# Pooling the per-unit query, score and sample-state buffers under one shared tag, and re-staging the recurrence units

A Trainium2 kernel in Tile, reviewed for correctness before it was run.

## The reference

~~~python
import jax, jax.numpy as jnp
from jax import lax
import numpy as np
D_MODEL = 1024
BATCH = 1
SEQ = 1024
DEPTH = 1
DEC_BATCH = 8
DEC_SEQ = 8
PAST_LEN = 8192
PAGE_SIZE = 128
D_MIX = D_MODEL
D_A = D_MIX // 2
D_B = D_MIX - D_A
HEAD_A = 128
H_A = D_A // HEAD_A
DK = HEAD_A
DV = HEAD_A
HEAD_B = 128
H_B = D_B // HEAD_B
CHUNK_A = 64
CHUNK_B = 128
D_IN = 4 * D_A + 3 * D_B
EPS = 1e-6
kernel_name = "hymba_hgrn2_chunkmlp_step"
def _rms_norm(x, g):
    xf = x.astype(jnp.float32)
    y = xf * lax.rsqrt(jnp.mean(xf * xf, axis=-1, keepdims=True) + EPS)
    return (y * g.astype(jnp.float32)).astype(x.dtype)
def _layer_norm(x, g, b):
    xf = x.astype(jnp.float32)
    mu = jnp.mean(xf, axis=-1, keepdims=True)
    var = jnp.mean(jnp.square(xf - mu), axis=-1, keepdims=True)
    y = (xf - mu) * lax.rsqrt(var + EPS)
    return (y * g.astype(jnp.float32) + b.astype(jnp.float32)).astype(x.dtype)
def _hgrn2_chunked(q, logf, k, v, s0):
    B, L, H, _ = q.shape
    C = min(CHUNK_A, L)
    n_chunks = -(-L // C)
    pad = n_chunks * C - L
    def to_chunks(a):
        a = jnp.pad(a, ((0, 0), (0, pad), (0, 0), (0, 0)))
        return a.reshape(B, n_chunks, C, H, a.shape[-1]).transpose(1, 0, 2, 3, 4)
    mask = jnp.tril(jnp.ones((C, C), dtype=bool))[None, :, :, None, None]
    def step(S, inp):
        qc, lfc, kc, vc = inp
        b = jnp.cumsum(lfc, axis=1)
        o_inter = jnp.einsum('bthk,bhkv->bthv', qc * jnp.exp(b), S)
        diff = b[:, :, None] - b[:, None, :]
        decay = jnp.where(mask, jnp.exp(jnp.where(mask, diff, 0.0)), 0.0)
        scores = jnp.einsum('bthk,btshk,bshk->bhts', qc, decay, kc)
        o_intra = jnp.einsum('bhts,bshv->bthv', scores, vc)
        b_last = b[:, -1]
        S_new = jnp.exp(b_last)[..., None] * S + jnp.einsum(
            'bshk,bshv->bhkv', kc * jnp.exp(b_last[:, None] - b), vc)
        return S_new, o_inter + o_intra
    s_final, o = lax.scan(step, s0, (to_chunks(q), to_chunks(logf), to_chunks(k), to_chunks(v)))
    o = o.transpose(1, 0, 2, 3, 4).reshape(B, n_chunks * C, H, v.shape[-1])[:, :L]
    return o, s_final
def _chunk_spatial_mix(v, w_s, b_s):
    B, L, H, E = v.shape
    n_chunks = -(-L // CHUNK_B)
    pad = n_chunks * CHUNK_B - L
    vc = jnp.pad(v, ((0, 0), (0, pad), (0, 0), (0, 0))).reshape(B, n_chunks, CHUNK_B, H, E)
    w_causal = jnp.where(jnp.tril(jnp.ones((CHUNK_B, CHUNK_B), dtype=bool))[None], w_s, 0.0)
    out = jnp.einsum('hts,bnshe->bnthe', w_causal, vc) + b_s.T[None, None, :, :, None]
    return out.reshape(B, n_chunks * CHUNK_B, H, E)[:, :L]
def _mixer_layer(x, s0, lb, norm_g, w_in, hgrn_norm_g, sgu_ln_g, sgu_ln_b, w_s, b_s, w_out):
    B, L, _ = x.shape
    h = _rms_norm(x, norm_g)
    proj = jnp.einsum('bld,de->ble', h, w_in)
    splits = [D_A, 2 * D_A, 3 * D_A, 4 * D_A, 4 * D_A + D_B, 4 * D_A + 2 * D_B]
    q, f, i, z_a, u, v, z_b = jnp.split(proj, splits, axis=-1)
    qf = jax.nn.silu(q.astype(jnp.float32)).reshape(B, L, H_A, DK)
    lbr = lb.reshape(H_A, DK)
    forget = lbr + (1.0 - lbr) * jax.nn.sigmoid(f.astype(jnp.float32)).reshape(B, L, H_A, DK)
    logf = jnp.log(forget)
    k = 1.0 - forget
    vi = i.astype(jnp.float32).reshape(B, L, H_A, DV)
    o_a, s_new = _hgrn2_chunked(qf, logf, k, vi, s0.astype(jnp.float32))
    o_a = _rms_norm(o_a, hgrn_norm_g.reshape(H_A, DV)).reshape(B, L, D_A)
    o_a = o_a * jax.nn.silu(z_a.astype(jnp.float32))
    u = jax.nn.gelu(u)
    v_n = _layer_norm(jax.nn.gelu(v), sgu_ln_g, sgu_ln_b).reshape(B, L, H_B, HEAD_B)
    sgu = u.reshape(B, L, H_B, HEAD_B) * _chunk_spatial_mix(v_n, w_s, b_s)
    o_b = sgu.reshape(B, L, D_B) * jax.nn.silu(z_b)
    mixed = jnp.concatenate([o_a.astype(x.dtype), o_b.astype(x.dtype)], axis=-1)
    out = x + jnp.einsum('ble,ed->bld', mixed, w_out)
    n_open = L - ((L - 1) // CHUNK_B) * CHUNK_B
    v_open = v_n[:, L - n_open:]
    return out, s_new.astype(s0.dtype), v_open
def setup_inputs(seed: int = 0) -> dict:
    key = jax.random.key(seed)
    ks = jax.random.split(key, 14)
    f32 = jnp.float32
    x_prompt = jax.random.normal(ks[0], (BATCH, SEQ, D_MODEL), f32)
    x_sample = jax.random.normal(ks[1], (DEC_BATCH, DEC_SEQ, D_MODEL), f32)
    state_hgrn = 0.3 * jax.random.normal(ks[2], (DEPTH, DEC_BATCH, H_A, DK, DV), f32)
    norm_g = 1.0 + 0.02 * jax.random.normal(ks[3], (DEPTH, D_MODEL), f32)
    w_in = jax.random.normal(ks[4], (DEPTH, D_MODEL, D_IN), f32) * D_MODEL ** -0.5
    lb_logits = 0.5 * jax.random.normal(ks[5], (DEPTH + 1, D_A), f32)
    hgrn_norm_g = 1.0 + 0.02 * jax.random.normal(ks[6], (DEPTH, D_A), f32)
    sgu_ln_g = 1.0 + 0.02 * jax.random.normal(ks[7], (DEPTH, D_B), f32)
    sgu_ln_b = 0.02 * jax.random.normal(ks[8], (DEPTH, D_B), f32)
    w_s = jax.random.normal(ks[9], (DEPTH, H_B, CHUNK_B, CHUNK_B), f32) * CHUNK_B ** -0.5
    b_s = 1.0 + 0.1 * jax.random.normal(ks[10], (DEPTH, H_B, CHUNK_B), f32)
    w_out = jax.random.normal(ks[11], (DEPTH, D_MIX, D_MODEL), f32) * D_MIX ** -0.5
    final_norm_g = 1.0 + 0.02 * jax.random.normal(ks[12], (D_MODEL,), f32)
    return {"x_prompt": x_prompt, "x_sample": x_sample, "state_hgrn": state_hgrn,
            "norm_g": norm_g, "w_in": w_in, "lb_logits": lb_logits,
            "hgrn_norm_g": hgrn_norm_g, "sgu_ln_g": sgu_ln_g, "sgu_ln_b": sgu_ln_b,
            "w_s": w_s, "b_s": b_s, "w_out": w_out, "final_norm_g": final_norm_g}
def reference(x_prompt, x_sample, state_hgrn, norm_g, w_in, lb_logits, hgrn_norm_g,
              sgu_ln_g, sgu_ln_b, w_s, b_s, w_out, final_norm_g):
    lower_bounds = jnp.cumsum(jax.nn.softmax(lb_logits.astype(jnp.float32), axis=0), axis=0)
    B = x_prompt.shape[0]
    xp, xs = x_prompt, x_sample
    sp_list, ss_list, vp_list, vs_list = [], [], [], []
    for l in range(DEPTH):
        lw = (lower_bounds[l], norm_g[l], w_in[l], hgrn_norm_g[l], sgu_ln_g[l], sgu_ln_b[l],
              w_s[l], b_s[l], w_out[l])
        s0_p = jnp.zeros((B, H_A, DK, DV), state_hgrn.dtype)
        xp, sp, vp = _mixer_layer(xp, s0_p, *lw)
        xs, ss, vs = _mixer_layer(xs, state_hgrn[l], *lw)
        sp_list.append(sp); ss_list.append(ss); vp_list.append(vp); vs_list.append(vs)
    y_prompt = _rms_norm(xp, final_norm_g)
    y_sample = _rms_norm(xs, final_norm_g)
    state_hgrn_prompt = jnp.stack(sp_list, axis=0)
    state_hgrn_sample = jnp.stack(ss_list, axis=0)
    v_chunk_prompt = jnp.stack(vp_list, axis=0)
    v_chunk_sample = jnp.stack(vs_list, axis=0)
    return (y_prompt, y_sample, state_hgrn_prompt, state_hgrn_sample, v_chunk_prompt, v_chunk_sample)
_first_inputs = setup_inputs
def setup_inputs(seed=0):
    import zlib
    import numpy as np
    out = dict(_first_inputs(seed))
    spreads = {}
    factors = {}
    for name, (base, spread) in spreads.items():
        noise = np.random.default_rng([zlib.crc32(name.encode()), seed]).standard_normal(out[name].shape)
        drawn = base * np.exp(spread * noise) if base else spread * noise
        out[name] = __import__('jax').numpy.asarray(drawn.astype(out[name].dtype))
    for name, factor in factors.items():
        out[name] = (out[name] * factor).astype(out[name].dtype)
    return out
_narrow_inputs = setup_inputs
def setup_inputs(seed=0):
    out = dict(_narrow_inputs(seed))
    wider = {'hgrn_norm_g': 8.4, 'sgu_ln_g': 3.18, 'sgu_ln_b': 3.33, 'final_norm_g': 3.25}
    for name, times in wider.items():
        mean = out[name].mean()
        out[name] = (mean + times * (out[name] - mean)).astype(out[name].dtype)
    return out
_drawn_inputs = setup_inputs
def setup_inputs(seed=0):
    import zlib
    import numpy as np
    out = dict(_drawn_inputs(seed))
    spreads = {}
    factors = {}
    for name, (base, spread) in spreads.items():
        noise = np.random.default_rng([zlib.crc32(name.encode()), seed]).standard_normal(out[name].shape)
        drawn = base * np.exp(spread * noise) if base else spread * noise
        out[name] = __import__('jax').numpy.asarray(drawn.astype(out[name].dtype))
    for name, factor in factors.items():
        out[name] = (out[name] * factor).astype(out[name].dtype)
    return out
~~~

## The kernel before

This version passed the check below.

Parts that the change does not touch are left out, as marked.

~~~python
from collections import deque
from contextlib import ExitStack
import numpy as np
import concourse.bass as bass
import concourse.tile as tile
from concourse import mybir
from concourse._compat import with_exitstack
F32 = mybir.dt.float32
F32R = mybir.dt.float32r
AF = mybir.ActivationFunctionType
ALU = mybir.AluOpType
AX = mybir.AxisListType
PSUM = bass.MemoryType.PSUM
P = 128
D = 1024
KD = 8
SEQ = 1024
NB = 8
NS = 64
T = SEQ + NS
NH = 4
NT = 9
EPS = 1e-6
URGENT = 400
HALVES = (slice(0, 512), slice(512, 1024))
LAG = 3
GELU_C = 0.044715
GELU_S = 2.0 * 0.7978845608028654 * GELU_C
GROUPS = ((0, 384, 3), (384, 768, 3), (768, 1088, 2))
Q_COL, F_COL, I_COL, ZA_COL, U_COL, V_COL, ZB_COL = (512 * j for j in range(7))
# ... lines 31 to 72 left out
CONSTS, CCOL = build_consts()
@with_exitstack
def trunk(ctx, tc, x_prompt, x_sample, state, norm_g, w_in, lb_logits, hgrn_g, ln_g, ln_b, w_s, b_s, w_out,
          final_g, consts, y_prompt, y_sample, st_prompt, st_sample, vc_prompt, vc_sample):
    nc = tc.nc
    V, S, G, PE = nc.vector, nc.scalar, nc.gpsimd, nc.tensor
# ... lines 79 to 87 left out
    keep = ctx.enter_context(tc.tile_pool(name="keep", bufs=1))
    wst = ctx.enter_context(tc.tile_pool(name="wst", bufs=2))
    hpool = tc.alloc_tile_pool(name="hpool", bufs=1, side="right")
    we = tc.alloc_tile_pool(name="we", bufs=3, side="right")
    psm = ctx.enter_context(tc.tile_pool(name="psm", bufs=3, space=PSUM))
    pss = ctx.enter_context(tc.tile_pool(name="pss", bufs=2, space=PSUM))
    psx = ctx.enter_context(tc.tile_pool(name="psx", bufs=3, space=PSUM))
    def bank(pool, name):
        return pool.tile([P, 512], F32, tag=pool.name, name=name)
# ... lines 97 to 100 left out
    idt = keep.tile([P, P], F32, name="idt")
    cst = keep.tile([P, CONSTS.shape[1] - P], F32, name="cst")
# ... lines 103 to 105 left out
    half_c = keep.tile([P, 8], F32, name="half_c")
    euler = keep.tile([P, 8], F32, name="euler")
    vm = keep.tile([P, 8, 9 * P], F32, name="vm")
    vis = keep.tile([P, 512], F32, name="vis")
    hT = hpool.tile([P, 2, KD, T], F32R, name="hT")
    col12 = keep.tile([P, 12], F32, name="col12")
    lb = keep.tile([P, NH], F32, name="lb")
    lb1 = keep.tile([P, NH], F32, name="lb1")
    qs = keep.tile([P, 8, 80], F32, name="qs")
    fs = keep.tile([P, NH, NS], F32, name="fs")
    ks = keep.tile([P, NH, NS], F32, name="ks")
    zs = keep.tile([P, NH, NS], F32, name="zs")
    wtm = tc.alloc_tile_pool(name="wtm", bufs=8, reuse_waits="tile")
    px = tc.alloc_tile_pool(name="px", bufs=1, reuse_waits="tile")
    hs = wtm.tile([P, KD, 2, NS], F32R, tag="hs", bufs=1, name="hs")
    xts = {}
    def load_x(i):
        t0, n = tiles[i]
        xt = px.tile([P, D], F32, tag="xt", bufs=3, name=f"xt{i}")
        x = xp[t0:t0 + n] if i < 8 else xs
        for c in (HALVES if i == 0 else (slice(0, D),)):
            nc.sync.dma_start(xt[:n, c], x[:, c])
        xts[i] = xt
# ... lines 129 to 132 left out
    gB = px.tile([P, D], F32, name="gB")
    nc.sync.dma_start(gB, norm_g[0].partition_broadcast(P))
    nc.sync.dma_start(idt, consts[:, 0:P])
    warm = px.tile([P, 512], F32, tag="fb", name="warm")[:, :P]
# ... lines 137 to 145 left out
    def square_x(i):
        n = tiles[i][1]
        xt = xts[i]
        xn = px.tile([P, D], F32, tag="xn", bufs=2, name=f"xn{i}")
        ss = px.tile([P, 2], F32, tag="ss", bufs=2, name=f"ss{i}")
        if i == 0:
# ... lines 152 to 155 left out
            G.tensor_tensor(ss[:, 0:1], ss[:, 0:1], half_c[:, 0:1], op=ALU.pow)
        else:
            S.activation(xn[:n], xt[:n], AF.Square, accum_out=ss[:n, 0:1])
            rsqrt_mean(ss[:n, 0:1], ss[:n, 0:1], 1, D, n)
# ... lines 160 to 194 left out
    def load_wtm(col, k, stage):
        st = stage[0].tile([P, 512], F32, tag=stage[1], name=f"wst{col}_{k}")
        nc.sync.dma_start(st, win[k * P:(k + 1) * P, col:col + 512])
        hi = wtm.tile([P, 512], F32R, tag="wth", name=f"wth{col}_{k}")
        lo = wtm.tile([P, 512], F32R, tag="wtl", name=f"wtl{col}_{k}")
        wparts[col, k] = (hi, lo, st)
    def high_wtm(col, k):
        hi, lo, st = wparts[col, k]
        S.activation(hi, st, AF.Copy)
    def low_wtm(col, k, eng):
        hi, lo, st = wparts[col, k]
        eng.tensor_tensor(lo, st, hi.bitcast(F32), op=ALU.subtract)
        wparts[col, k] = (hi, lo)
    def tm_part(ps, col, i, ks):
        t0, n = tiles[i]
        for k in ks:
            wh, wl = wparts[col, k]
            h, l = (hT[:, j, k, t0:t0 + n] for j in range(2))
            if i < 8:
                pairs = ((h, wh), (l, wh), (h, wl))
            else:
                pairs = ((hs[:, k].rearrange("p j t -> p (j t)"), wh), (h, wl))
            for p, (a, w) in enumerate(pairs):
                m = P if p == 0 else n
                mmul(ps[:m], lhsT=a, rhs=w, start=(k == 0 and p == 0), stop=(k == 7 and p == len(pairs) - 1),
                     skip_group_check=i == 8)
# ... lines 221 to 224 left out
    def folded(pool, ps, name, tags):
        a = pool.tile([P, 512], F32, tag=tags[0], bufs=tags[1], name=f"{name}a")
        b = pool.tile([P, 512], F32, tag=tags[2], bufs=tags[3], name=f"{name}b")
# ... lines 228 to 231 left out
    def evac_i(i, ps):
        if i < 8:
            S.activation(vm[:, 0:4, i * P:i * P + P], ps.rearrange("p (h e) -> p h e", h=NH), AF.Copy)
        else:
            a, b = folded(px, ps, "ifold", ("fa", 1, "fb", 1))
            V.tensor_tensor(vis, a, b, op=ALU.add)
    stages = [(we, "weh")] * 3 + [(we, "wel")] * 3 + [(wst, "wst")] * 2
    seq = [0, 1, 2, 3, 8, 4, 5, 6, 7]
    for k in range(KD):
        load_wtm(I_COL, k, stages[k])
        if k == 3:
            load_x(1)
# ... lines 244 to 296 left out
    for k in range(KD):
        load_wtm(V_COL, k, stages[k])
        high_wtm(V_COL, k)
        low_wtm(V_COL, k, G if k in (3, 6) else V)
    px.release()
    pv_ = tc.alloc_tile_pool(name="pv", bufs=1, reuse_waits="tile")
    bsB = pv_.tile([P, NH, P], F32, name="bsB")
    lnB = [pv_.tile([P, 512], F32, name=f"lnB{j}") for j in range(2)]
    WT = pv_.tile([P, NH, P], F32, name="WT")
    WTs = pv_.tile([NS, NH, NB, 8], F32, name="WTs")
    rows = pv_.tile([12, P], F32, name="rows12")
    ws = pv_.tile([P, NH, P], F32, tag="va", bufs=2, name="ws")
# ... lines 309 to 314 left out
    def small_setup_1():
# ... lines 316 to 319 left out
        m = pv_.tile([P, NH], F32, name="lbm")
        e = pv_.tile([P, 2, NH], F32, name="lbe")
# ... lines 322 to 337 left out
    def small_setup_3():
        ps = bank(psx, "psws")
        pv = ps[:NS, :32].rearrange("p (h t) -> p h t", h=NH)
        w8 = pv_.tile([8, NH, 8], F32, name="w8")
# ... lines 342 to 347 left out
    def evac_v(i, ps):
        n = tiles[i][1]
        if i == 8:
            fa, fb = folded(pv_, ps, "vfold", ("fa", 1, "fb", 1))
            src = fb[:n]
            V.tensor_tensor(src, fa[:n], fb[:n], op=ALU.add)
        else:
            src = ps[:n]
        a = pv_.tile([P, 512], F32, tag="va", bufs=2, name=f"va{i}")[:n]
        vn = pv_.tile([P, 512], F32, tag="vg", bufs=4, name=f"vg{i}")[:n]
# ... lines 358 to 361 left out
        st = pv_.tile([P, 6], F32, tag="bst", bufs=2, name=f"bst{i}")[:n]
        mv = pv_.tile([P, 2], F32, tag="bmv", bufs=2, name=f"bmv{i}")[:n]
        rs = pv_.tile([P, 1], F32, tag="brs", bufs=2, name=f"brs{i}")[:n]
        V.bn_stats(st, vn)
        V.bn_aggr(mv, st)
        rsqrt_mean(rs, mv[:, 1:2], 1, 1.0, n)
        V.tensor_scalar(vn, vn, mv[:, 0:1], rs, op0=ALU.subtract, op1=ALU.mult)
# ... lines 369 to 375 left out
    def mix(i):
# ... lines 377 to 380 left out
        for h in range(NH):
            rhs = WT[:, h] if i < 8 else WTs[:, h].rearrange("p b t -> p (b t)")
            mmul(pv[:, h], lhsT=vn[:, h * P:(h + 1) * P], rhs=rhs, start=True, stop=True)
        if i < 8:
            V.tensor_tensor(vm[:, 4:8, t0:t0 + n], pv, bsB, op=ALU.add)
        else:
            for h in range(NH):
                V.tensor_tensor(vm[:, 4 + h, t0:t0 + n].rearrange("p (b t) -> p b t", b=NB),
# ... lines 389 to 398 left out
    def load_we():
# ... lines 400 to 403 left out
        hi = we.tile([P, KD, P], F32R, tag="weh", name=f"weh{kind}{h}")
        lo = we.tile([P, KD, P], F32R, tag="wel", name=f"wel{kind}{h}")
        for b in range(2):
            st = wst.tile([P, 4, P], F32, tag="wst", name=f"wes{kind}{h}_{b}")
            nc.sync.dma_start(st, win[b * 512:(b + 1) * 512, col:col + P].rearrange("(k p) e -> p k e", p=P))
            S.activation(hi[:, 4 * b:4 * b + 4], st, AF.Copy)
            G.tensor_tensor(lo[:, 4 * b:4 * b + 4], st, hi[:, 4 * b:4 * b + 4].bitcast(F32), op=ALU.subtract)
        wes[kind, h] = (hi, lo)
    def et_group(kind, h, g):
# ... lines 413 to 437 left out
    pw = ctx.enter_context(tc.tile_pool(name="pw", bufs=1, reuse_waits="tile"))
    pe = ctx.enter_context(tc.tile_pool(name="pe", bufs=1, reuse_waits="tile"))
    ph = tc.alloc_tile_pool(name="ph", bufs=1, reuse_waits="tile")
    def sig_of(ps, scale=1.0, src=None):
        n = ps.shape[1]
        sg = pe.tile([P, 384], F32, tag="sg", bufs=2, name="sg")[:, :n]
        S.activation(sg, ps if src is None else src, AF.Sigmoid, scale=scale)
        return sg
    units = {}
    born = deque()
    def evac_f(h, g, ps):
        n = 128 * GROUPS[g][2]
        sg = sig_of(ps)
        fk = ph.tile([P, 2, 384], F32, tag="fk", bufs=3, name=f"fk{h}_{g}")
# ... lines 452 to 458 left out
    def evac_q(h, g, ps):
        n = 128 * GROUPS[g][2]
        sg = sig_of(ps)
        qv = ph.tile([P, 12, 80], F32, tag="qv1", bufs=3, name=f"qv1_{h}_{g}")
# ... lines 463 to 467 left out
    def evac_u(h, g, ps):
        a, b, _ = GROUPS[g]
        x2 = pe.tile([P, 384], F32, tag="sg", bufs=2, name="x2")[:, :b - a]
# ... lines 471 to 483 left out
    def evac_za(h, g, ps):
        a, b, nch = GROUPS[g]
        n = 128 * nch
        sg = sig_of(ps)
        mult(sg[:, :n], sg[:, :n], ps[:, :n])
# ... lines 489 to 496 left out
    def level1(q1, f, nblk):
        f4 = f.rearrange("p (b r) -> p b r", r=4)
        n4 = f4.shape[1]
        p2 = ph.tile([P, 192], F32, tag="p2", name="p2")[:, :2 * n4].rearrange("p (b r) -> p b r", r=2)
        a4 = ph.tile([P, 96], F32, tag="a4", name="a4")[:, :n4]
# ... lines 502 to 516 left out
        S.activation(k4v[:, :, 3], kv[:, :, 3], AF.Copy)
        mult(k4v[:, :, 2], kv[:, :, 2], f4[:, :, 3])
        mult(k4v[:, :, 1], kv[:, :, 1], p2[:, :, 1])
        mult(k4v[:, :, 0], kv[:, :, 0], f4[:, :, 1])
        mult(k4v[:, :, 0], k4v[:, :, 0], p2[:, :, 1])
    mask = const("mask")
    umask = mask.bitcast(mybir.dt.uint32)
    blk = const("blk").rearrange("p (j t) -> p j t", j=4)
    def level1_scores(d, pv, nc2):
        bc = lambda a, b, r: umask[:, a:b].rearrange("p (b r) -> p b r", r=r).unsqueeze(1).to_broadcast(
            [P, nc2, (b - a) // r, r])
        mult(d, pv[:, :, 0:32], mask[:, 0:32].unsqueeze(1).to_broadcast([P, nc2, 32]))
        d4 = d.rearrange("p c (b r) -> p c b r", r=4)
        for a, b, r in ((32, 56, 3), (56, 72, 2), (72, 80, 1)):
            V.copy_predicated(d4[:, :, :, 4 - r:4], bc(a, b, r), pv[:, :, a:b].rearrange("p c (b r) -> p c b r", r=r))
    states = {}
    class Unit:
        def __init__(self, h, g, qv, f, k):
            self.h, self.g, self.qv, self.f, self.k = h, g, qv, f, k
            self.t0, _, self.nch = GROUPS[g]
            self.n = 128 * self.nch
            self.c0 = self.t0 // P
            self.stages = [(LAG + (h + g == 0), self.scores), (1, self.updates), (1, self.outputs), (1, self.turn)]
        def new(self, tag, cols, bufs=1):
            return ph.tile([P, cols], F32, tag=tag, bufs=bufs, name=f"{tag}_{self.h}_{self.g}")
        def factors(self):
            new, n, nch, k = self.new, self.n, self.nch, self.k
            nblk = n // 32
            nb16 = n // 16
            f4, fb, p2, a4, versions = level1(self.qv, self.f, nblk)
            q4 = new("qv4", 24 * 28).rearrange("p (b c) -> p b c", c=28)[:, :nb16]
            q4v = q4[:, :, 0:16].rearrange("p (b two) (m r) -> p b two m r", two=2, r=4)
            for r, src in enumerate(versions):
                for two in range(2):
                    mult(q4v[:, :, two, :, r], src[:, :, 4 * two:4 * two + 4, 0], fb[:, :, 4 * two:4 * two + 4, 0])
            k4 = new("k4", 384)[:, :n]
            keys4(k, k4, f4, p2)
            a4b = a4.rearrange("p (b j) -> p b j", j=4)
            q4j = q4[:, :, 0:16].rearrange("p b (j r) -> p b j r", r=4)
            a8 = new("a8", 48)[:, :n // 8].rearrange("p (b j) -> p b j", j=2)
            a16 = new("a16", 24)[:, :nb16]
            mult(a8, a4b[:, :, 0:4:2], a4b[:, :, 1:4:2])
            mult(a16, a8[:, :, 0], a8[:, :, 1])
            g2 = q4[:, :, 16:24].rearrange("p b (j r) -> p b j r", r=4)
            g3 = q4[:, :, 24:28]
# ... lines 562 to 574 left out
            mult(k16j[:, :, 1], kj[:, :, 1], a8[:, :, 1:2].to_broadcast([P, nb16, 4]))
            mult(k16j[:, :, 0], kj[:, :, 0], a4b[:, :, 1:2].to_broadcast([P, nb16, 4]))
            mult(k16j[:, :, 0], k16j[:, :, 0], a8[:, :, 1:2].to_broadcast([P, nb16, 4]))
            a16b = a16.rearrange("p (b j) -> p b j", j=2)
            a32 = new("a32", 12)[:, :nblk]
            mult(a32, a16b[:, :, 0], a16b[:, :, 1])
            q32 = new("qv32", 672)[:, :224 * nch].rearrange("p (c x) -> p c x", x=224)
            q16b = q16.rearrange("p (c j m r) -> p c j m r", j=4, m=2, r=16)
            a16c = a16.rearrange("p (c j m) -> p c j m", j=4, m=2)
            for j, o in enumerate((0, 32, 128, 192)):
                S.activation(q32[:, :, o:o + 16], q16b[:, :, j, 0], AF.Copy)
                mult(q32[:, :, o + 16:o + 32], q16b[:, :, j, 1], a16c[:, :, j, 0:1].to_broadcast([P, nch, 16]))
            k32 = new("k32", 384)[:, :n]
            kj, k32j = (t.rearrange("p (b m r) -> p b m r", m=2, r=16) for t in (k16, k32))
            S.activation(k32j[:, :, 1], kj[:, :, 1], AF.Copy)
            mult(k32j[:, :, 0], kj[:, :, 0], a16b[:, :, 1:2].to_broadcast([P, nblk, 16]))
            a = a32.rearrange("p (c j) -> p c j", j=4)
            seg = lambda o: q32[:, :, o:o + 32]
            ab = lambda j: a[:, :, j:j + 1].to_broadcast([P, nch, 32])
            mult(seg(64), seg(128), ab(1))
            mult(seg(160), seg(192), ab(2))
            mult(seg(96), seg(160), ab(1))
            q128 = new("q128", 384)[:, :n]
            q1 = q128.rearrange("p (c x) -> p c x", x=128)
            S.activation(q1[:, :, 0:32], seg(0), AF.Copy)
            mult(q1[:, :, 32:128].rearrange("p c (j t) -> p c j t", j=3), q32[:, :, 32:128].rearrange("p c (j t) -> p c j t", j=3),
                 a[:, :, 0:1].unsqueeze(3).to_broadcast([P, nch, 3, 32]))
            k128 = new("k128", 384)[:, :n]
            kk, k1 = (t.rearrange("p (c j r) -> p c j r", j=4, r=32) for t in (k32, k128))
            a64 = new("a64", 6)[:, :2 * nch].rearrange("p (c j) -> p c j", j=2)
            a128 = new("a128", 3, 2)[:, :nch]
            mult(a64, a[:, :, 0:4:2], a[:, :, 1:4:2])
            mult(a128, a64[:, :, 0], a64[:, :, 1])
            S.activation(k1[:, :, 3], kk[:, :, 3], AF.Copy)
            mult(k1[:, :, 2], kk[:, :, 2], ab(3))
            mult(k1[:, :, 1], kk[:, :, 1], a64[:, :, 1:2].to_broadcast([P, nch, 32]))
            mult(k1[:, :, 0], kk[:, :, 0], ab(1))
            mult(k1[:, :, 0], k1[:, :, 0], a64[:, :, 1:2].to_broadcast([P, nch, 32]))
            self.q4, self.q16, self.q32, self.q128 = q4, q16, q32, q128
            self.k4, self.k16, self.k32, self.k128, self.a128 = k4, k16, k32, k128, a128
        def scores(self):
            n, nch = self.n, self.nch
            q4, q16, q32 = self.q4, self.q16, self.q32
            self.st = self.new("st", 384)[:, :n].rearrange("p (c j t) -> p c j t", c=nch, j=4)
            for ca in range(0, nch, 2):
                m = min(2, nch - ca)
                ps = bank(pss, f"sc{self.h}_{self.g}_{ca}")
                pv = ps[:, :240 * m].rearrange("p (c x) -> p c x", c=m)
                for c in range(ca, ca + m):
                    o = lambda j, lo, hi: pv[32 * j:32 * j + 32, c - ca, lo:hi]
                    w = lambda k, j: k[:, 128 * c + 32 * j:128 * c + 32 * j + 32]
                    for j in range(4):
                        mmul(o(j, 0, 80), lhsT=w(self.k, j), rhs=self.qv[:, 4 * c + j], start=True, stop=True)
                    for j in range(4):
                        b = 8 * c + 2 * j
                        mmul(o(j, 80, 128).rearrange("p (b c) -> p b c", b=2), lhsT=w(self.k4, j), rhs=q4[:, b:b + 2, 4:28],
                             start=True, stop=True)
                    for j in range(4):
                        t = 128 * c + 32 * j
                        mmul(o(j, 128, 144), lhsT=w(self.k16, j), rhs=q16[:, t + 16:t + 32], start=True, stop=True)
                    for j, (lo, hi) in enumerate(((32, 128), (128, 192), (192, 224))):
                        mmul(o(j, 144 + 32 * j, 240), lhsT=w(self.k32, j), rhs=q32[:, c, lo:hi], start=True, stop=True)
                d = ph.tile([P, 2, 32], F32, tag="d", bufs=2, name=f"d{self.h}_{self.g}_{ca}")[:, :m]
                level1_scores(d, pv, m)
                d16 = d.rearrange("p c (b r) -> p c b r", r=16)
                v16 = pv[:, :, 80:128].rearrange("p c (b x) -> p c b x", b=2)
                u16 = umask[:, 80:128].rearrange("p (b x) -> p b x", b=2)
                for a, b in ((0, 12), (12, 20), (20, 24)):
                    r = b - a
                    V.copy_predicated(d16[:, :, :, 16 - r:16], u16[:, :, a:b].unsqueeze(1).to_broadcast([P, m, 2, r]),
                                      v16[:, :, :, a:b])
                V.copy_predicated(d[:, :, 16:32], umask[:, 128:144].unsqueeze(1).to_broadcast([P, m, 16]), pv[:, :, 128:144])
                sp = self.st[:, ca:ca + m]
                for c in range(m):
                    mult(sp[:, c], d[:, c].unsqueeze(1).to_broadcast([P, 4, 32]), blk, G)
                sf = sp.rearrange("p c j t -> p c (j t)")
                for j in range(3):
                    S.activation(sf[32 * j:32 * j + 32, :, 32 * j + 32:], pv[32 * j:32 * j + 32, :, 144 + 32 * j:240], AF.Copy)
            ps = bank(psx, f"kt{self.h}_{self.g}")
            for c in range(nch):
                PE.transpose(ps[:, c * P:c * P + P], self.k128[:, c * P:c * P + P], idt)
            self.kt = self.new("kt", 512)
            S.activation(self.kt[:, :n], ps[:, :n], AF.Copy)
        def updates(self):
            h, g, nch = self.h, self.g, self.nch
            ps = bank(psx, f"u{h}_{g}")
            for c in range(nch):
                mmul(ps[:, c * P:c * P + P], lhsT=self.kt[:, c * P:c * P + P], rhs=vm[:, h, (self.c0 + c) * P:(self.c0 + c + 1) * P],
                     start=True, stop=True)
            sn = ph.tile([P, 3, P], F32, tag="S", bufs=2, name=f"S{h}_{g}")
            prev = states.get(h)
            self.s_in = [prev]
            for c in range(nch):
                u = ps[:, c * P:c * P + P]
                if prev is None:
                    V.tensor_copy(sn[:, c], u)
                else:
                    V.scalar_tensor_tensor(sn[:, c], prev, self.a128[:, c:c + 1], u, op0=ALU.mult, op1=ALU.add)
                prev = sn[:, c]
                self.s_in.append(prev)
            states[h] = prev
            if g == 2:
                nc.sync.dma_start(st_prompt[0, 0, h], prev)
        def outputs(self):
            h, g, n, nch = self.h, self.g, self.n, self.nch
            ps = bank(psx, f"o{h}_{g}")
            for c in range(nch):
                o = ps[:, c * P:c * P + P]
                s0 = self.s_in[c]
                mmul(o, lhsT=self.st[:, c].rearrange("p j t -> p (j t)"), rhs=vm[:, h, (self.c0 + c) * P:(self.c0 + c + 1) * P],
                     start=True, stop=s0 is None)
                if s0 is not None:
                    mmul(o, lhsT=self.q128[:, c * P:c * P + P], rhs=s0, start=False, stop=True)
            on = self.new("on", 512)
            ss = self.new("oss", 3, 2)[:, :nch]
            for c in range(nch):
                S.activation(on[:, c * P:c * P + P], ps[:, c * P:c * P + P], AF.Square, accum_out=ss[:, c:c + 1])
            rsqrt_mean(ss, ss, nch, P)
            for c in range(nch):
                S.activation(on[:, c * P:c * P + P], ps[:, c * P:c * P + P], AF.Copy, scale=ss[:, c:c + 1])
            self.on = on
        def turn(self):
            h, n = self.h, self.n
            ps = bank(psx, f"ot{h}_{self.g}")
            for c in range(self.nch):
                PE.transpose(ps[:, c * P:c * P + P], self.on[:, c * P:c * P + P], idt)
            S.activation(vm[:, h, self.t0:self.t0 + n], ps[:, :n], AF.Copy, scale=col12[:, 8 + h:9 + h])
    class Sample:
        def __init__(self):
            self.stages = [(LAG, self.scores)] + [(1, lambda j=j: self.step(j)) for j in range(6)]
        def new(self, tag, cols, bufs=1, dtype=F32):
            return ph.tile([P, cols], dtype, tag=tag, bufs=bufs, name=f"s_{tag}")
        def factors(self):
            new = self.new
            n = NH * NS
            f = fs.rearrange("p h t -> p (h t)")
            k = ks.rearrange("p h t -> p (h t)")
            f4, fb, p2, a4, versions = level1(qs, f, n // 32)
            q4 = new("q16", n)
            q4v = q4.rearrange("p (b m r) -> p b m r", m=8, r=4)
            for r, src in enumerate(versions):
                mult(q4v[:, :, :, r], src[:, :, :, 0], fb[:, :, :, 0])
            k4 = new("k4", n)
            keys4(k, k4, f4, p2)
            a4b = a4.rearrange("p (b j) -> p b j", j=2)
            q8, k8 = new("q128", n), new("qv4", 2 * n)
            q4j, q8j, k4j = (t.rearrange("p (b j r) -> p b j r", j=2, r=4) for t in (q4, q8, k4))
            S.activation(q8j[:, :, 0], q4j[:, :, 0], AF.Copy)
            mult(q8j[:, :, 1], q4j[:, :, 1], a4b[:, :, 0:1].to_broadcast([P, n // 8, 4]))
            k8d = k8.rearrange("p (h d s) -> p h d s", h=NH, d=2)
            for x in range(2):
                k8j = k8d[:, :, x].rearrange("p h (b j r) -> p h b j r", j=2, r=4)
                k4h = k4.rearrange("p (h b j r) -> p h b j r", h=NH, j=2, r=4)
                S.activation(k8j[:, :, :, 1], k4h[:, :, :, 1], AF.Copy)
                mult(k8j[:, :, :, 0], k4h[:, :, :, 0],
                     a4b[:, :, 1].rearrange("p (h b) -> p h b", h=NH).unsqueeze(3).to_broadcast([P, NH, NB, 4]))
            self.a8 = new("a8", n // 8)
            mult(self.a8, a4b[:, :, 0], a4b[:, :, 1])
            self.k, self.k4, self.q4j, self.q8, self.k8d = k, k4, q4j, q8, k8d
            vh = new("k16", 512, dtype=F32R)
            S.activation(vh, vis, AF.Copy)
            V.tensor_tensor(vh[NS:], vis[NS:], vh[NS:].bitcast(F32), op=ALU.subtract)
            self.vh = vh
        def scores(self):
            ps = bank(pss, "s_sc")
            pv = ps[:, :192].rearrange("p (c x) -> p c x", c=2)
            for p in range(2):
                w = lambda k, j: k[:, 128 * p + 32 * j:128 * p + 32 * j + 32]
                for j in range(4):
                    mmul(pv[32 * j:32 * j + 32, p, 0:80], lhsT=w(self.k, j), rhs=qs[:, 4 * p + j], start=True, stop=True)
                for j in range(4):
                    b = 16 * p + 4 * j
                    mmul(pv[32 * j:32 * j + 32, p, 80:96].rearrange("p (b r) -> p b r", r=4), lhsT=w(self.k4, j),
                         rhs=self.q4j[:, b:b + 4, 1], start=True, stop=True)
            d = self.new("d", 64, 2).rearrange("p (c t) -> p c t", c=2)
            level1_scores(d, pv, 2)
            um = const("mask_s").bitcast(mybir.dt.uint32)[:, 80:96].rearrange("p (b r) -> p b r", r=4)
            V.copy_predicated(d.rearrange("p c (b r) -> p c b r", r=8)[:, :, :, 4:8], um.unsqueeze(1).to_broadcast([P, 2, 4, 4]),
                              pv[:, :, 80:96].rearrange("p c (b r) -> p c b r", r=4))
            self.st = self.new("st", 256).rearrange("p (c j t) -> p c j t", c=2, j=4)
            for p in range(2):
                mult(self.st[:, p], d[:, p].unsqueeze(1).to_broadcast([P, 4, 32]), blk, G)
            ps = bank(psx, "s_kt")
            for h in range(NH):
                PE.transpose(ps[:, h * P:h * P + P], self.k8d[:, h].rearrange("p d s -> p (d s)"), idt)
            kh = self.new("on", 512, dtype=F32R)
            kl = self.new("kt", 512, dtype=F32R)
            S.activation(kh, ps, AF.Copy)
            V.tensor_tensor(kl, ps, kh.bitcast(F32), op=ALU.subtract)
            self.kh, self.kl = kh, kl
            self.po = bank(pss, "s_o")
            self.s0, self.vb, self.qm = {}, {}, {}
            self.load(0)
            self.queries(0)
        def load(self, p):
            for hh in range(2):
                for x in range(2):
                    tag, bufs = ("qv1", 3) if (p, hh) == (1, 0) else ("s_s0", 4)
                    s0 = ph.tile([P, 4, P], F32, tag=tag, bufs=bufs, name=f"s0_{p}{hh}{x}")
                    nc.sync.dma_start(s0, state[0, 4 * x:4 * x + 4, 2 * p + hh].rearrange("b k v -> k b v"))
                    self.s0[2 * p + hh, x] = s0
        def queries(self, p):
            qm = ph.tile([P, 4, 4, 32], F32, tag="qv32", name=f"qm_{p}")
            four = const("four").rearrange("p (b t) -> p b t", b=4)
            for j in range(4):
                mult(qm[:, j], self.q8[:, 128 * p + 32 * j:128 * p + 32 * j + 32].unsqueeze(1).to_broadcast([P, 4, 32]), four, G)
            self.qm[p] = qm
        def values(self, h):
            for x in range(2):
                vb = ph.tile([P, 4, P], F32R, tag="fk", bufs=3, name=f"vb_{h}_{x}")
                mult(vb, self.vh[:, h * P:h * P + P].bitcast(F32).unsqueeze(1).to_broadcast([P, 4, P]),
                     const("seq2")[:, 4 * x:4 * x + 4].unsqueeze(2).to_broadcast([P, 4, P]))
                self.vb[h, x] = vb
        def step(self, j):
            if j in (0, 3):
                self.rows(j // 3)
            if j in (1, 2, 3, 4):
                self.state(j - 1)
            if j in (0, 1, 2, 3):
                self.values(j)
# ... lines 795 to 797 left out
            if j == 4:
                self.outputs()
            if j == 5:
                self.turn()
        def rows(self, p):
            po, qm = self.po[:, p * P:p * P + P], self.qm[p]
            for j in range(4):
                h = 2 * p + j // 2
                mmul(po[32 * j:32 * j + 32], lhsT=self.st[:, p, j], rhs=vis[:, h * P:h * P + P], start=True, stop=False)
            for b in range(4):
                for j in range(4):
                    mmul(po[32 * j:32 * j + 32], lhsT=qm[:, j, b], rhs=self.s0[2 * p + j // 2, j % 2][:, b], start=False,
                         stop=b == 3)
        def state(self, h):
            for x in range(2):
# ... lines 813 to 821 left out
                nc.sync.dma_start(st_sample[0, four, h].rearrange("b k v -> k b v"), s0)
        def outputs(self):
            on = self.new("q16", 256)
            ss = self.new("oss", 3, 2)[:, :2]
# ... lines 826 to 830 left out
            self.on = on
        def turn(self):
            ps = bank(psx, "s_ot")
            for p in range(2):
                PE.transpose(ps[:, p * P:p * P + P], self.on[:, p * P:p * P + P], idt)
            for h in range(NH):
                o, g = ps[:, h * NS:h * NS + NS], col12[:, 8 + h:9 + h]
                turned[h] = True
                if h in gated:
                    V.scalar_tensor_tensor(vm[:, h, SEQ:T], o, g, zs[:, h], op0=ALU.mult, op1=ALU.mult)
                else:
                    V.tensor_scalar(vm[:, h, SEQ:T], o, g, None, op0=ALU.mult)
    wo = {}
    def load_wo(pool, k, stage, lo_eng):
        hi = pool.tile([P, D], F32R, name=f"woh{k}")
        lo = pool.tile([P, D], F32R, name=f"wol{k}")
        for b in range(2):
            c = slice(512 * b, 512 * b + 512)
            st = stage[0].tile([P, 512], F32, tag=stage[1], bufs=stage[2], name=f"wos{k}_{b}")
            nc.sync.dma_start(st, wout[k * P:(k + 1) * P, c])
            S.activation(hi[:, c], st, AF.Copy)
            lo_eng.tensor_tensor(lo[:, c], st, hi[:, c].bitcast(F32), op=ALU.subtract)
        wo[k] = (hi, lo)
    running = []
# ... lines 855 to 858 left out
    for m, (kind, h, g) in enumerate(order):
        ps = first[m] if m < 3 else et_group(kind, h, g)
        with urgent():
            evac[kind](h, g, ps)
# ... lines 863 to 867 left out
        for r in list(running):
# ... lines 869 to 873 left out
            if not todo:
                running.remove(r)
        if head_unit is not None and m - head_since >= head_unit.stages[0][0]:
            with urgent():
                head_unit.stages.pop(0)[1]()
            running.append([head_unit, head_unit.stages, m])
            head_unit = None
        if head_unit is None and born:
# ... lines 882 to 888 left out
    pc1 = ctx.enter_context(tc.tile_pool(name="pc1", bufs=1, reuse_waits="tile"))
# ... lines 890 to 892 left out
    def split_m(i):
        t0, n = tiles[i]
        t = pc1.tile([P, 2, 8, P], F32R, tag="mhl", bufs=2, name=f"mhl{i}")
        if i < 8:
            hi, lo = t[:, 0], t[:, 1]
        else:
            t = t.rearrange("p j k t -> p (j k t)")[:, :1024].rearrange("p (k j t) -> p k j t", j=2, t=NS)
            hi, lo = t[:, :, 0], t[:, :, 1]
# ... lines 901 to 905 left out
    pc = tc.alloc_tile_pool(name="pc", bufs=1, side="right", reuse_waits="tile")
    cseq = [0, 1, 2, 3, 8, 4, 5, 6, 7]
    xrs = {}
    def load_r(i):
        t0, n = tiles[i]
        xr = pc.tile([P, D], F32, tag="xr", bufs=2, name=f"xr{i}")
        nc.sync.dma_start(xr[:n], xp[t0:t0 + n] if i < 8 else xs)
        xrs[i] = xr
    split_m(0)
# ... lines 915 to 918 left out
    fgB = pc.tile([P, D], F32, name="fgB")
# ... lines 920 to 922 left out
    def out_part(ps, i, c, ks):
        n = tiles[i][1]
        mt = split[i]
        for k in ks:
            wh, wl = wo[k]
            if i < 8:
                pairs = ((mt[:, 0, k], wh), (mt[:, 1, k], wh), (mt[:, 0, k], wl))
            else:
                pairs = ((mt[:, k].rearrange("p j t -> p (j t)"), wh), (mt[:, k, 0], wl))
            for p, (a, w) in enumerate(pairs):
                mm = P if p == 0 or i < 8 else n
                mmul(ps[:mm, :c.stop - c.start], lhsT=a, rhs=w[:, c], start=(k == korder[0] and p == 0),
                     stop=(k == korder[-1] and p == len(pairs) - 1), skip_group_check=i == 8)
    def finish(i, parts):
        t0, n = tiles[i]
        xr = xrs.pop(i)
        r = pc.tile([P, D], F32, tag="r", bufs=2, name=f"r{i}")
        junk = pc.tile([P, 512], F32, tag="junk", bufs=2, name=f"junk{i}")
        ss = pc.tile([P, 4], F32, tag="fss", bufs=2, name=f"fss{i}")
        for j, (ps, c) in enumerate(parts):
            w = c.stop - c.start
            V.tensor_tensor(r[:n, c], ps[:n, :w], xr[:n, c], op=ALU.add)
            if i == 8:
                fa = pc.tile([P, 512], F32, tag="junk", bufs=2, name=f"cfa{j}")
# ... lines 947 to 950 left out
            if j + 1 < len(parts):
                if j:
                    V.tensor_tensor(ss[:n, 0:1], ss[:n, 0:1], ss[:n, j:j + 1], op=ALU.add)
                else:
                    V.tensor_scalar(ss[:n, 0:1], ss[:n, 0:1], D * EPS, None, op0=ALU.add)
            else:
                V.tensor_scalar(ss[:n, 0:1], ss[:n, 0:1], ss[:n, j:j + 1], 1.0 / D, op0=ALU.add, op1=ALU.mult)
                G.tensor_tensor(ss[:n, 0:1], ss[:n, 0:1], half_c[:n, 0:1], op=ALU.pow)
            mult(r[:n, c], r[:n, c], fgB[:n, c])
        y = yp[t0:t0 + n] if i < 8 else ys
        for lo, hi, act in ((0, 320, False), (640, 1024, True), (320, 640, False)):
            if act:
                S.activation(r[:n, lo:hi], r[:n, lo:hi], AF.Copy, scale=ss[:n, 0:1])
            else:
                V.tensor_scalar(r[:n, lo:hi], r[:n, lo:hi], ss[:n, 0:1], None, op0=ALU.mult)
            if i == cseq[-1]:
# ... lines 967 to 976 left out
    for a, i in enumerate(cseq):
        cols = HALVES if a < NT - 1 else (slice(0, 512), slice(512, 768), slice(768, 1024))
        got = []
        for b, c in enumerate(cols):
# ... lines 981 to 989 left out
_INS = ["x_prompt", "x_sample", "state_hgrn", "norm_g", "w_in", "lb_logits", "hgrn_norm_g", "sgu_ln_g", "sgu_ln_b",
        "w_s", "b_s", "w_out", "final_norm_g"]
_OUTS = [(1, SEQ, D), (NB, 8, D), (1, 1, NH, P, P), (1, NB, NH, P, P), (1, 1, P, NH, P), (1, NB, 8, NH, P)]
def kernel(**inputs):
# ... lines 994 to 997 left out
    for name in _INS:
        a = np.ascontiguousarray(inputs[name])
        arrays[f"in_{name}"] = a
        args.append(nc.dram_tensor(f"in_{name}", a.shape, mybir.dt.from_np(a.dtype), kind="ExternalInput").ap())
    arrays["in_consts"] = CONSTS
    args.append(nc.dram_tensor("in_consts", CONSTS.shape, F32, kind="ExternalInput").ap())
    for i, shape in enumerate(_OUTS):
        args.append(nc.dram_tensor(f"out_{i}", shape, F32, kind="ExternalOutput").ap())
# ... lines 1006 to 1010 left out
~~~

## The change

The change replaces the single-slot `q128` and `st` buffers and the four-slot `s_s0` buffers with one four-slot tag, `ring`, of 512 columns. Consecutive units can then overlap further, and the pool takes less SBUF. The key transpose moves out of `scores` into its own `keys` stage, and `outputs` and `turn` each wait one step more after the stage before them, to give the engines more slack. The sample's decayed queries move to the `k32` slot, because `q128` no longer exists.

~~~diff
--- before.py
+++ after.py
@@ -535,9 +535,9 @@
             self.h, self.g, self.qv, self.f, self.k = h, g, qv, f, k
             self.t0, _, self.nch = GROUPS[g]
             self.n = 128 * self.nch
             self.c0 = self.t0 // P
-            self.stages = [(LAG + (h + g == 0), self.scores), (1, self.updates), (1, self.outputs), (1, self.turn)]
+            self.stages = [(LAG + (h + g == 0), self.scores), (1, self.keys), (1, self.updates), (2, self.outputs), (2, self.turn)]
         def new(self, tag, cols, bufs=1):
             return ph.tile([P, cols], F32, tag=tag, bufs=bufs, name=f"{tag}_{self.h}_{self.g}")
         def factors(self):
             new, n, nch, k = self.new, self.n, self.nch, self.k
@@ -593,9 +593,9 @@
             ab = lambda j: a[:, :, j:j + 1].to_broadcast([P, nch, 32])
             mult(seg(64), seg(128), ab(1))
             mult(seg(160), seg(192), ab(2))
             mult(seg(96), seg(160), ab(1))
-            q128 = new("q128", 384)[:, :n]
+            q128 = new("ring", 512, 4)[:, :n]
             q1 = q128.rearrange("p (c x) -> p c x", x=128)
             S.activation(q1[:, :, 0:32], seg(0), AF.Copy)
             mult(q1[:, :, 32:128].rearrange("p c (j t) -> p c j t", j=3), q32[:, :, 32:128].rearrange("p c (j t) -> p c j t", j=3),
                  a[:, :, 0:1].unsqueeze(3).to_broadcast([P, nch, 3, 32]))
@@ -614,9 +614,9 @@
             self.k4, self.k16, self.k32, self.k128, self.a128 = k4, k16, k32, k128, a128
         def scores(self):
             n, nch = self.n, self.nch
             q4, q16, q32 = self.q4, self.q16, self.q32
-            self.st = self.new("st", 384)[:, :n].rearrange("p (c j t) -> p c j t", c=nch, j=4)
+            self.st = self.new("ring", 512, 4)[:, :n].rearrange("p (c j t) -> p c j t", c=nch, j=4)
             for ca in range(0, nch, 2):
                 m = min(2, nch - ca)
                 ps = bank(pss, f"sc{self.h}_{self.g}_{ca}")
                 pv = ps[:, :240 * m].rearrange("p (c x) -> p c x", c=m)
@@ -649,8 +649,10 @@
                     mult(sp[:, c], d[:, c].unsqueeze(1).to_broadcast([P, 4, 32]), blk, G)
                 sf = sp.rearrange("p c j t -> p c (j t)")
                 for j in range(3):
                     S.activation(sf[32 * j:32 * j + 32, :, 32 * j + 32:], pv[32 * j:32 * j + 32, :, 144 + 32 * j:240], AF.Copy)
+        def keys(self):
+            n, nch = self.n, self.nch
             ps = bank(psx, f"kt{self.h}_{self.g}")
             for c in range(nch):
                 PE.transpose(ps[:, c * P:c * P + P], self.k128[:, c * P:c * P + P], idt)
             self.kt = self.new("kt", 512)
@@ -716,9 +718,9 @@
                 mult(q4v[:, :, :, r], src[:, :, :, 0], fb[:, :, :, 0])
             k4 = new("k4", n)
             keys4(k, k4, f4, p2)
             a4b = a4.rearrange("p (b j) -> p b j", j=2)
-            q8, k8 = new("q128", n), new("qv4", 2 * n)
+            q8, k8 = new("k32", n), new("qv4", 2 * n)
             q4j, q8j, k4j = (t.rearrange("p (b j r) -> p b j r", j=2, r=4) for t in (q4, q8, k4))
             S.activation(q8j[:, :, 0], q4j[:, :, 0], AF.Copy)
             mult(q8j[:, :, 1], q4j[:, :, 1], a4b[:, :, 0:1].to_broadcast([P, n // 8, 4]))
             k8d = k8.rearrange("p (h d s) -> p h d s", h=NH, d=2)
@@ -750,9 +752,9 @@
             level1_scores(d, pv, 2)
             um = const("mask_s").bitcast(mybir.dt.uint32)[:, 80:96].rearrange("p (b r) -> p b r", r=4)
             V.copy_predicated(d.rearrange("p c (b r) -> p c b r", r=8)[:, :, :, 4:8], um.unsqueeze(1).to_broadcast([P, 2, 4, 4]),
                               pv[:, :, 80:96].rearrange("p c (b r) -> p c b r", r=4))
-            self.st = self.new("st", 256).rearrange("p (c j t) -> p c j t", c=2, j=4)
+            self.st = self.new("ring", 512, 4)[:, :256].rearrange("p (c j t) -> p c j t", c=2, j=4)
             for p in range(2):
                 mult(self.st[:, p], d[:, p].unsqueeze(1).to_broadcast([P, 4, 32]), blk, G)
             ps = bank(psx, "s_kt")
             for h in range(NH):
@@ -768,9 +770,9 @@
             self.queries(0)
         def load(self, p):
             for hh in range(2):
                 for x in range(2):
-                    tag, bufs = ("qv1", 3) if (p, hh) == (1, 0) else ("s_s0", 4)
+                    tag, bufs = ("qv1", 3) if (p, hh) == (1, 0) else ("ring", 4)
                     s0 = ph.tile([P, 4, P], F32, tag=tag, bufs=bufs, name=f"s0_{p}{hh}{x}")
                     nc.sync.dma_start(s0, state[0, 4 * x:4 * x + 4, 2 * p + hh].rearrange("b k v -> k b v"))
                     self.s0[2 * p + hh, x] = s0
         def queries(self, p):
~~~

## The check

The check is the build for the chip, then a run in the instruction-level simulator with its race detector on. The run must end, and the outputs must be finite and agree with the reference within bounds. The ways it can end:

A. it passes
B. a data race: two accesses to the same memory (SBUF, PSUM or DRAM) that nothing orders, a PSUM bank conflict among them
C. a semaphore race: a wait that different increments can meet, or an increment or clear that is not ordered with a wait and can change what the wait sees
D. deadlock or hang: instructions wait on each other for ever, whether the build finds the cycle, the simulator stops, or the run times out
E. NaN or inf turns up in an output or on the way
F. wrong values: finite, but they differ from the reference by more than the check allows
G. a read of memory that was never written or still holds another tile's data, or an access out of bounds
H. the build refuses the kernel: no space, an operand or instruction that the hardware rules do not allow, or a check of the builder such as low-precision accumulation
I. the chip stops the program with an error

## The review, before the run

**Space and shapes.** Before, these buffers took 384 + 384 + 4·512 = 2816 columns. Now `ring` takes 4·512 = 2048. Every user asks for 512 columns with bufs 4, and `[P, 4, P]` is also 512. The slices `[:, :n]` with n ≤ 384 and `[:, :256]` fit. Safe.

**Prompt units on `ring`.** A unit holds `q128` from `factors` and `st` from `scores`, both until `outputs`. Say A scores at step m. It runs `keys` at m+1, `updates` at m+2 and `outputs` at m+4. B brings `q128` at about m and `st` at about m+3, which makes four tiles. C's `q128` is a fifth and waits for A's `outputs`. Those depend on nothing of C, so the wait resolves.

**`keys` split.** B's `factors` may be emitted before A's `keys`, so B's single-slot `k128` waits for A's transposes. Those need only `k128`, `idt`, a `psx` bank and `kt`. A's `kt` waits at most for an earlier unit's `updates`. No cycle.

**State chain.** `updates` still run in unit order. `S` with two slots and `a128` with two slots are freed by earlier units' `outputs` and `updates`. Safe.

**`q8` in `k32`.** There are n = 256 columns in a 384-column slot, held until `queries(1)`. `q128` was also a single slot held over the same span, so the waiting is of the same kind as before.

**Sample on `ring`: the place that deserves the least trust.** `Sample.scores` takes `self.st = self.new("ring", 512, 4)[:, :256]` and then calls `self.load(0)`. For p = 0 the test `(p, hh) == (1, 0)` is never true, so all four state tiles take `("ring", 4)`. The first-write order is `st`, `s0_000`, `s0_001`, `s0_010`, `s0_011`: five tiles on four slots. Before the change, `st` had its own slot and `s_s0` had four.

The question is whether any of the first four can be freed before the fifth is needed.

- `rows(0)` reads `st` at p = 0, then loops `for b in range(4): for j in range(4)` over `self.s0[2 * p + j // 2, j % 2]`. At b = 0, j = 3 it needs `s0_011`, the tile without a slot.
- `st` is not free. `rows(1)`, at step 3, reads `self.st[:, 1, j]` and writes the same `po` bank. Accesses to one PSUM bank of one tile keep code order, so `rows(1)` cannot start before `rows(0)` ends.
- `s0_000` and `s0_001` are not free. The b = 1..3 matmuls of `rows(0)` read them after b = 0, j = 3. `state(0)` and its store out of `s0` must follow those reads.
- `s0_010` is likewise read at b = 1..3 and then used by `state(1)`.

So the load of `s0_011` waits for a release, every release waits for `rows(0)`, and `rows(0)` waits for `s0_011`. Finishing earlier units frees at most four slots in all, so this does not help. Reordering other ready work does not break the cycle either.

One escape would be hoisting `rows(1)`'s `st` matmuls ahead of the rest of `rows(0)`. Per-bank ordering forbids it. It would also be harmful: the Trainium skill's page "PSUM — Partial Sum Buffer" says a starting matmul clears the written bits of the whole bank on its quadrants, so `rows(0)` would lose partial sums.

**Races, uninitialised reads, numerics.** Dependencies and slot reuse are tracked automatically, and no arithmetic is altered. The longer unit tail relies on the drain of `running`, which is partly not shown; it is a small risk.

Chances: A 9%, B 1%, C 1%, D 83%, E 1%, F 2%, G 1%, H 2%, I 0%.

Forecast: D

## The result

The version deadlocked.

~~~text
DeadlockException: Deadlock detected!
Tile qm_1_5164 (needed by I-5165, InstTensorTensor from kernel.py::98) is waiting for a slot of tag 'qv32' of pool 'ph' (bufs=1); all of that tag's slots are held by qm_0_5052.
Tile vb_1_1_5162 (needed by I-5163, InstTensorTensor from kernel.py::98) is waiting for a slot of tag 'fk' of pool 'ph' (bufs=3); all of that tag's slots are held by vb_0_0_5110, vb_0_1_5112, vb_1_0_5160.
Tile s0_011_5050 (needed by I-5051, InstDMACopy from kernel.py::776) is waiting for a slot of tag 'ring' of pool 'ph' (bufs=4); all of that tag's slots are held by s0_000_5044, s0_001_5046, s0_010_5048, s_ring_5031.
If the tiles on a line above must be live at the same time, raise bufs= for their tag or give some of them another tag.
  line 1008, in kernel: with tile.TileContext(nc) as tc:
~~~

## The repair

A later version passed the same check. Against the failing version:

~~~diff
--- before.py
+++ after.py
@@ -747,19 +747,19 @@
                 for j in range(4):
                     b = 16 * p + 4 * j
                     mmul(pv[32 * j:32 * j + 32, p, 80:96].rearrange("p (b r) -> p b r", r=4), lhsT=w(self.k4, j),
                          rhs=self.q4j[:, b:b + 4, 1], start=True, stop=True)
             d = self.new("d", 64, 2).rearrange("p (c t) -> p c t", c=2)
             level1_scores(d, pv, 2)
             um = const("mask_s").bitcast(mybir.dt.uint32)[:, 80:96].rearrange("p (b r) -> p b r", r=4)
             V.copy_predicated(d.rearrange("p c (b r) -> p c b r", r=8)[:, :, :, 4:8], um.unsqueeze(1).to_broadcast([P, 2, 4, 4]),
                               pv[:, :, 80:96].rearrange("p c (b r) -> p c b r", r=4))
-            self.st = self.new("ring", 512, 4)[:, :256].rearrange("p (c j t) -> p c j t", c=2, j=4)
+            self.st = self.new("k128", 384)[:, :256].rearrange("p (c j t) -> p c j t", c=2, j=4)
             for p in range(2):
                 mult(self.st[:, p], d[:, p].unsqueeze(1).to_broadcast([P, 4, 32]), blk, G)
             ps = bank(psx, "s_kt")
             for h in range(NH):
                 PE.transpose(ps[:, h * P:h * P + P], self.k8d[:, h].rearrange("p d s -> p (d s)"), idt)
             kh = self.new("on", 512, dtype=F32R)
             kl = self.new("kt", 512, dtype=F32R)
             S.activation(kh, ps, AF.Copy)
             V.tensor_tensor(kl, ps, kh.bitcast(F32), op=ALU.subtract)
~~~

## Why

**The fault.** Two lines together ask for five live tiles on a tag with four slots. In `Sample.scores`, `self.st = self.new("ring", 512, 4)[:, :256]` takes one. Then `self.load(0)` takes four, because for p = 0 the test `(p, hh) == (1, 0)` is never true and every tile gets `("ring", 4)`. Before the change `st` was on a separate tag, which it shared with the units' `st`, and the four state tiles of `load(0)` had the four slots of `s_s0`.

**Code order.** Tiles of one tag get slots in the order in which the code first writes them.
- `s_ring_5031` comes first. `Sample.new` names its tile `s_{tag}`, so this is the sample's `st`.
- Next come `s0_000_5044`, `s0_001_5046` and `s0_010_5048`, from `load(0)`.
- Last is `s0_011_5050`, the waiter.

All four holders precede the waiter, and the message's `ring` line lists exactly these four.

**Why no holder lets go.** `rows(0)` runs in `step(0)`, after `scores`. At b = 0, j = 3 its loop reads `self.s0[2 * p + j // 2, j % 2]`, which is `self.s0[1, 1]`, named `s0_011`. That tile has no slot, so its load cannot start and `rows(0)` cannot finish.
- The three loaded tiles are read again by `rows(0)` at b = 1 to 3. They are later stored by `state(0)` and `state(1)`.
- `st` has readers in `rows(1)`, at step 3. These write the same `po` bank as `rows(0)`, so they come after it.

Every release waits for `rows(0)`, which waits for the fifth tile, which waits for a release.

**The other two lines of the message.** They fit as consequences.
- `qm_1` comes after `qm_0` in code order and wants the one `qv32` slot. `qm_0` is read by the stuck `rows(0)`.
- `vb_1_1` comes after `vb_0_0`, `vb_0_1` and `vb_1_0`, which hold the three `fk` slots. The first two are made by `values(0)`, and `step` calls `state(0)` one step after that. Most of `state` is left out, so what exactly held its reads of them back is not shown.

**The repair.** Its one line moves the sample's `st` to `self.new("k128", 384)[:, :256]`. `ring` then has four tiles from `load(0)` for four slots, so `s0_011` can load once earlier units' tiles have left the tag, and `rows(0)` can run. `state(0)` and its store then free two slots for the ring tiles of `load(1)`.

The 256 columns fit in 384. In the code shown, the sample makes no other use of `k128`. Its earlier users are units whose `k128` is last read by the transposes in `keys`, which do not depend on the sample. This cures the fault: tiles that live at the same time now have enough slots.

**What has nothing to do with it.** The later version keeps the unit's `q128` and `st` on `ring`, the separate `keys` stage, the longer stage delays, and `q8` in `k32`. It passed with all of them. No unit tile holds a slot in any line of the message.

**Not settled.** Raising `ring` to five slots would also remove the shortage, but that was not run.

## On a chip

The build stops here, so nothing reaches a chip. The circular wait comes from the kernel's own data flow and its slot counts, so a build that let it through would leave the matmuls of `rows(0)` waiting for a load that can never start. The Trainium skill's page "Debugging Trainium Hangs" names an unsatisfiable set of dependencies as a usual cause of a hang; no chip run is shown.

## The review in hindsight

The review was right, in both the letter and the cause. The deciding step was listing the first writes on `ring` after the rename: "five tiles on four slots". It then checked each holder for a reader that could finish early. It found that `rows(0)` needs `s0_011` at b = 0, j = 3 and that `st` lives on until `rows(1)`. The waiter and the four holders it listed are the ones on the message's `ring` line.

It did not follow the stall on to `qv32` and `fk`, which the tool also lists. Those lines fit as consequences of the same cycle, so the forecast lost nothing by it. Its remark that `q8` is held until `queries(1)` rests on a call in lines left out, but nothing in the verdict depends on it.

## What to carry to other kernels

When separate tags are merged into one, list the tiles of the new tag in first-write order and count how many must be live at once at the tightest consumer. Do this for every class that uses the tag, not only the one the change was made for. Here the prompt units worked on `ring`, while the sample needed one `st` and four state tiles on four slots. A holder can give its slot to the waiting tile only when every access to the holder that is still to come can run without that tile.
